# A change to a kernel

A Trainium2 kernel in Tile. Each change is traced through the code before it is run; then its result is given, and at the end why.

## The inputs

From the reference program:

~~~python
D_MODEL = 1024
BATCH = 1
SEQ = 512
DEPTH = 1
PLE_DIM = 256
HEAD_DIM = 64
BRANCH_WIDTH = D_MODEL // 2
N_BRANCHES = 3
NSA_HEADS = BRANCH_WIDTH // HEAD_DIM
NSA_KV_GROUPS = 2
NSA_HPG = NSA_HEADS // NSA_KV_GROUPS
NSA_KV_WIDTH = NSA_KV_GROUPS * HEAD_DIM
NSA_GATE_WIDTH = 3 * NSA_HEADS
CMP_BLOCK = 32
CMP_STRIDE = 16
CMP_HIDDEN = 2 * HEAD_DIM
SEL_BLOCK = 64
SEL_TOPK = 16
WINDOW = 512
Q_BLOCK = 128
SG_GROUPS = 8
SG_CHUNK = 128
RWKV_HEADS = BRANCH_WIDTH // HEAD_DIM
DECAY_LORA = 64
AAA_LORA = 64
RK_SHIFT_WIDTH = 3 * BRANCH_WIDTH + DECAY_LORA + AAA_LORA
IN_SIZES = (BRANCH_WIDTH, 6 * NSA_KV_WIDTH, NSA_GATE_WIDTH, BRANCH_WIDTH,
            BRANCH_WIDTH, BRANCH_WIDTH, BRANCH_WIDTH,
            RK_SHIFT_WIDTH, BRANCH_WIDTH, N_BRANCHES * D_MODEL)
N_IN = 7 * BRANCH_WIDTH + 6 * NSA_KV_WIDTH + NSA_GATE_WIDTH + RK_SHIFT_WIDTH + N_BRANCHES * D_MODEL
NORM_EPS = 1e-6
LN_EPS = 1e-5
GN_EPS = 64e-5
MASK_NEG = -1e30
FORCE_BONUS = 1e4
~~~

The reference program's inputs, by name, type and shape:

~~~text
x: float32 [1, 512, 1024]
p: float32 [1, 1, 512, 256]
norm_g: float32 [1, 1024]
w_in: float32 [1, 1024, 9112]
cmp_w1: float32 [1, 2, 32, 64, 128]
cmp_w2: float32 [1, 2, 128, 64]
cmp_pe: float32 [1, 2, 32, 64]
sg_ln_g: float32 [1, 512]
sg_ln_b: float32 [1, 512]
sg_w: float32 [1, 8, 128, 128]
sg_b: float32 [1, 8, 128]
rk_mu: float32 [1, 1664]
rk_w0: float32 [1, 512]
rk_w2: float32 [1, 64, 512]
rk_a0: float32 [1, 512]
rk_a2: float32 [1, 64, 512]
rk_kk: float32 [1, 8, 64]
rk_ka: float32 [1, 8, 64]
rk_rk: float32 [1, 8, 64]
rk_lnx_g: float32 [1, 512]
rk_lnx_b: float32 [1, 512]
w_branch: float32 [1, 3, 512, 1024]
w_o: float32 [1, 1024, 1024]
ple_norm_g: float32 [1, 1024]
w_ple_gate: float32 [1, 1024, 1024]
w_ple_proj: float32 [1, 256, 1024]
final_norm_g: float32 [1024]
~~~

## The kernel

This version passes the check below. Parts that the changes do not touch are left out, as marked.

~~~python
import math
from contextlib import ExitStack
import concourse.bass as bass
import concourse.tile as tile
from concourse import mybir
from concourse.masks import make_identity
from concourse._compat import with_exitstack
F32 = mybir.dt.float32
R = mybir.dt.float32r
BF = mybir.dt.bfloat16
AF = mybir.ActivationFunctionType
OP = mybir.AluOpType
AX = mybir.AxisListType
PSUM = bass.MemoryType.PSUM
NEG = -1e30
WE, NR, NH, NL = 560, 4, 5, 5
NG = 6
XL = "GV"
XB = 4
XP = 3
KL = "V"
KCA = 3
BS = 3
BO = 1
BP = 2
PS = "VVSG"
ATT = (3, 2, 1, 0)
HOLD = (-1,) * 12 + (3, 4, 5, 6)
CH = {("nz", 3): 7, ("nz", 2): 5}
C0 = math.exp(-0.5)
O_NQ, O_NKC, O_NVC, O_NKS, O_NVS, O_NKW, O_NVW = 0, 512, 640, 768, 896, 1024, 1152
O_NZ, O_SU, O_SV, O_SZ, O_RS, O_RZ, O_MG = 1304, 1816, 2328, 2840, 3352, 5016, 5528
def f(ap):
    return ap.bitcast(F32)
@with_exitstack
def hybrid_kernel(ctx, tc, x, p, norm_g, w_in, cmp_w1, cmp_w2, cmp_pe, sg_ln_g, sg_ln_b, sg_w, sg_b,
# ... lines 37 to 39 left out
    V, S, G, PE, SY = nc.vector, nc.scalar, nc.gpsimd, nc.tensor, nc.sync
# ... lines 41 to 43 left out
    const = ctx.enter_context(tc.tile_pool(name="const", bufs=1))
    wp = ctx.enter_context(tc.tile_pool(name="wp", bufs=2))
    kp_ctx = ExitStack()
    keep = kp_ctx.enter_context(tc.tile_pool(name="keep", bufs=1))
    pmm = ctx.enter_context(tc.tile_pool(name="pmm", bufs=2, space=PSUM))
    def mm(o, a, b, start, stop, **kw):
        return PE.matmul(o, a, b, start=start, stop=stop, **kw).ins
    ph_ = {"l": V}
    def wload(segs, nk):
        n = sum(s[2] for s in segs)
        m = nk * n
        raw = wp.tile([128, WE], F32, tag="wr", name="wr", bufs=NR)
        h = wp.tile([128, WE], R, tag="wh", name="wh", bufs=NH)
        l = wp.tile([128, WE], R, tag="wl", name="wl", bufs=NL)
        v = raw[:, :m].rearrange("p (k n) -> p k n", n=n)
        o = 0
        for w, c0, cn, k0 in segs:
            SY.dma_start(v[:, :, o:o + cn], w.rearrange("(k p) c -> p k c", p=128)[:, k0:k0 + nk, c0:c0 + cn])
            o += cn
        S.copy(h[:, :m], raw[:, :m])
        ph_["l"].tensor_tensor(l[:, :m], raw[:, :m], f(h[:, :m]), OP.subtract)
        return (h[:, :m].rearrange("p (k n) -> p k n", n=n), l[:, :m].rearrange("p (k n) -> p k n", n=n))
    def wparts(segs, nk):
        per = WE // sum(s[2] for s in segs)
        hs, ls = [], []
        for k0 in range(0, nk, per):
            kn = min(per, nk - k0)
            h, l = wload([(w, c0, cn, k0) for w, c0, cn in segs], kn)
            for k in range(kn):
                hs.append(h[:, k, :])
                ls.append(l[:, k, :])
        return hs, ls
    ident = const.tile([128, 128], F32, name="ident")
    make_identity(nc, ident)
    identb = const.tile([128, 128], BF, name="identb")
    V.tensor_copy(identb, ident)
    trib = const.tile([128, 128], BF, name="trib")
    G.memset(trib, 0.0)
    G.affine_select(out=trib, in_=trib, pattern=[[-1, 128]], compare_op=OP.is_ge, fill=NEG, base=0,
                    channel_multiplier=1)
    cmask = const.tile([128, 4, 32], F32, name="cmask")
    G.memset(cmask, 0.0)
    G.affine_select(out=cmask, in_=cmask, pattern=[[128, 4], [-16, 32]], compare_op=OP.is_ge, fill=NEG,
                    base=-31, channel_multiplier=1)
    rowm = const.tile([128, 1], F32, name="rowm")
    G.memset(rowm, 1.0)
    G.affine_select(out=rowm, in_=rowm, pattern=[[0, 1]], compare_op=OP.is_ge, fill=0.0, base=-31,
                    channel_multiplier=1)
    gmask = const.tile([128, 2, 64], F32, name="gmask")
    G.memset(gmask, 1.0)
    for r in (0, 64):
        for ar in range(2):
            G.affine_select(out=gmask[r:r + 64, ar, :], in_=gmask[r:r + 64, ar, :], pattern=[[1, 64]],
                            compare_op=OP.is_ge, fill=0.0, base=ar - 1, channel_multiplier=-1)
    smask = const.tile([128, 8, 64], F32, name="smask")
    G.memset(smask, 1.0)
    G.memset(smask[:, :, 0:1], 0.0)
    tri = const.tile([128, 128], F32, name="tri")
    G.memset(tri, 1.0)
    G.affine_select(out=tri, in_=tri, pattern=[[1, 128]], compare_op=OP.is_ge, fill=0.0, base=0,
                    channel_multiplier=-1)
    mhalf = const.tile([128, 32], F32, name="mhalf")
    G.memset(mhalf, -0.5)
    bones = const.tile([128, 128], F32, name="bones")
    G.memset(bones, 0.0)
    G.memset(bones[0:64, 0:64], 1.0)
    G.memset(bones[64:128, 64:128], 1.0)
    hind = const.tile([128, 4, 8], F32, name="hind")
    G.memset(hind, 0.0)
# ... lines 113 to 115 left out
    ng8 = const.tile([8, 128], F32, name="ng8")
    ngp = const.tile([128, 8], F32, name="ngp")
    par = const.tile([128, 128], F32, name="par")
    pcol = {}
    def pc(nm, i=0, n=1):
        return par[:, pcol[nm] + i:pcol[nm] + i + n]
    hp_ctx = ExitStack()
    hp = hp_ctx.enter_context(tc.tile_pool(name="hp", bufs=1, side="right"))
    hH = hp.tile([128, 8, 512], R, name="hH")
    hL = hp.tile([128, 8, 512], R, name="hL")
    def fm_block(c0, n, evac, w=None, srcH=None, srcL=None, nk=8, pool=None):
        hs, ls = wparts([(w_in if w is None else w, c0, n)], nk)
        sH, sL = (hH, hL) if srcH is None else (srcH, srcL)
        ps = pmm.tile([128, 512], F32, tag="mm", name="mm_ps")
        for k in range(nk):
            mm(ps[:n], hs[k], sH[:, k, :], k == 0, False)
            mm(ps[:n], hs[k], sL[:, k, :], False, False)
            mm(ps[:n], ls[k], sH[:, k, :], False, k == nk - 1)
        evac(ps)
    def tm_chunk(segs, srcH, srcL, nk, evac):
        n = sum(s[2] for s in segs)
        hs, ls = wparts(segs, nk)
        for t in range(4):
            ts = slice(t * 128, (t + 1) * 128)
            ps = pmm.tile([128, 512], F32, tag="mm", name="mm_ps")
            for k in range(nk):
                mm(ps[:, :n], srcH[:, k, ts], hs[k], k == 0, False)
                mm(ps[:, :n], srcH[:, k, ts], ls[k], False, False)
                mm(ps[:, :n], srcL[:, k, ts], hs[k], False, k == nk - 1)
            evac(t, ps)
    hcp = []
    xp_ctx = ExitStack()
    xp = xp_ctx.enter_context(tc.tile_pool(name="xp", bufs=1))
    xps = xp_ctx.enter_context(tc.tile_pool(name="xps", bufs=XP, space=PSUM))
    xs_ = xp.tile([128, 4, 1024], F32, name="xs_")
    ssx = xp.tile([128, 4], F32, name="ssx")
    rsx = xp.tile([128, 4], F32, name="rsx")
# ... lines 153 to 156 left out
    pw = pw_ctx.enter_context(tc.tile_pool(name="pw", bufs=1, side="right"))
    prow = pw.tile([128, 128], F32, name="prow")
# ... lines 159 to 161 left out
    for nm, src in (("mu", rk_mu), ("w0", rk_w0), ("a0", rk_a0),
# ... lines 163 to 165 left out
        n = src.shape[1] // 128
        pls.append((prow[row:row + n, :], src[0].rearrange("(a b) -> a b", b=128)))
        pcol[nm] = row
        row += n
    pcol["pe"] = row
    for kv in range(2):
        for lh in range(2):
            pls.append((prow[row + kv * 16:row + kv * 16 + 16, lh * 64:lh * 64 + 64],
                        cmp_pe[0, kv, lh * 16:lh * 16 + 16, :]))
    row += 32
# ... lines 176 to 178 left out
        dr[nm] = tc.dram_tile([NG * 128 if nm == "sg" else 512, w], F32, name="dr_" + nm)
    ng_ps = xps.tile([128, 8], F32, tag="par", name="ng_ps", bufs=1)
    PE.transpose(ng_ps, ng8, ident[0:8, 0:8])
    V.tensor_copy(ngp, ng_ps)
    for t in range(4):
        ts = slice(t * 128, (t + 1) * 128)
        sqj = xp.tile([128, 1024], F32, tag="sqj", name="sqj", bufs=2)
        S.activation(sqj, xs_[:, t, :], AF.Square, accum_out=ssx[:, t:t + 1])
# ... lines 187 to 189 left out
        for a in range(2):
            ks = slice(4 * a, 4 * a + 4)
            ps = xps.tile([128, 4, 128], F32, tag="xt", name="xt_ps")
            for k in range(4):
                PE.transpose(ps[:, k, :], xs_[:, t, (4 * a + k) * 128:(4 * a + k + 1) * 128], ident)
            tg = xp.tile([128, 4, 128], F32, tag="tg", name="tg", bufs=XB)
            V.tensor_tensor(tg, ps, ngp[:, 4 * a:4 * a + 4].unsqueeze(2).to_broadcast([128, 4, 128]), OP.mult)
            hcp.append(S.copy(hH[:, ks, ts], tg).ins)
            (V if XL[a] == "V" else G).tensor_tensor(hL[:, ks, ts], tg, f(hH[:, ks, ts]), OP.subtract)
    xp_ctx.close()
    AR = keep.tile([128, 2, 4, 512], F32, name="AR")
    kt_, rt = AR[:, 0], AR[:, 1]
    vt = keep.tile([128, 4, 512], F32, name="vt")
    ph_["l"] = V if KL == "V" else G
    st_ctx = ExitStack()
    stp = st_ctx.enter_context(tc.tile_pool(name="stp", bufs=2))
    kcst = const.tile([128, 2, 2, 32], R, name="kcst")
    vcst = const.tile([32, 2, 128], R, name="vcst")
    cp_ctx = ExitStack()
    cpp = cp_ctx.enter_context(tc.tile_pool(name="cpp", bufs=1))
    cps = cp_ctx.enter_context(tc.tile_pool(name="cps", bufs=1, space=PSUM))
    kc2 = cpp.tile([128, 2, 2, 512], F32, name="kc2")
# ... lines 212 to 214 left out
    for half in range(2):
        c0 = half * 256
        for kv in range(2):
            hs, ls = wkc[kv]
            ps = pmm.tile([128, 512], F32, tag="mm", name="mm_ps")
            for k in range(8):
                mm(ps[:, :256], hs[k], hH[:, k, c0:c0 + 256], k == 0, False)
                mm(ps[:, :256], hs[k], hL[:, k, c0:c0 + 256], False, False)
                mm(ps[:, :256], ls[k], hH[:, k, c0:c0 + 256], False, k == 7)
            sh = 16 if half else 0
            with tc.issue_after(hcp[-1]):
                for g in range(2):
                    S.copy(kc2[0:64, kv, g, c0:c0 + 256], ps[g * 64:g * 64 + 64, :256])
                    S.copy(kc2[64:128, kv, g, c0 - sh:c0 + 240], ps[g * 64:g * 64 + 64, 16 - sh:256])
    for o, i in pls:
        SY.dma_start(o, i)
    pp_ps = cps.tile([128, 128], F32, tag="par", name="par_ps")
    PE.transpose(pp_ps, prow, ident)
    V.tensor_copy(par, pp_ps)
    pw_ctx.close()
    hw = const.tile([128, 3, 4], F32, name="hw")
# ... lines 236 to 238 left out
    omu = const.tile([128, 13], F32, name="omu")
    V.tensor_scalar(omu, pc("mu", 0, 13), -1.0, 1.0, op0=OP.mult, op1=OP.add)
    kam = const.tile([128, 4], F32, name="kam")
    V.tensor_scalar(kam, hw[:, 2, :], -1.0, 1.0, op0=OP.mult, op1=OP.add)
    ph_["l"] = G
    w2t = cpp.tile([128, 2, 128], F32, name="w2t")
    for kv in range(2):
        for d in range(2):
            SY.dma_start(w2t[:, kv, d * 64:d * 64 + 64], cmp_w2[0, kv])
    for kv in range(2):
        w1t = cpp.tile([128, 16, 128], F32, tag="w1t", name="w1t", bufs=2)
        for lh in range(2):
            SY.dma_start(w1t[lh * 64:lh * 64 + 64], cmp_w1[0, kv, lh * 16:lh * 16 + 16].rearrange("l d h -> d l h"))
        blk = cpp.tile([128, 16, 64], F32, tag="blk", name="blk", bufs=2)
        src = kc2[:, kv].rearrange("p g (n l) -> p l (g n)", l=16)
        V.tensor_tensor(blk, src, pc("pe", kv * 16, 16).unsqueeze(2).to_broadcast([128, 16, 64]), OP.add)
        hid = cps.tile([64, 128], F32, tag="hid", name="hid")
        for l in range(16):
            mm(hid, blk[:, l, :], w1t[:, l, :], l == 0, l == 15)
        th = cpp.tile([64, 128], F32, tag="th", name="th")
        S.activation(th, hid, AF.Tanh, scale=0.5)
        V.scalar_tensor_tensor(th, th, 1.0, hid, op0=OP.add, op1=OP.mult)
        slp = cps.tile([128, 64], F32, tag="slp", name="slp")
        PE.transpose(slp, th, ident[0:64, 0:64])
        sl = cpp.tile([128, 64], F32, tag="sl", name="sl")
        V.tensor_copy(sl, slp)
        if kv == 0:
            pk = cps.tile([128, 64], F32, tag="pk", name="pk")
            mm(pk, w2t[:, 0, :], sl, True, True)
            pk2 = pk.rearrange("p (g n) -> p g n", g=2)
            S.activation(kcst[:, :, 0, :], pk2, AF.Copy, scale=0.5)
            V.scalar_tensor_tensor(kcst[:, :, 1, :], pk2, 0.5, f(kcst[:, :, 0, :]), op0=OP.mult, op1=OP.subtract)
        else:
            for g in range(2):
                pk = cps.tile([32, 64], F32, tag="pk", name="pk")
                mm(pk, sl[:, g * 32:g * 32 + 32], w2t[:, 1, 0:64], True, True)
                S.activation(vcst[:, g, 0:64], pk, AF.Copy, scale=0.5)
                V.scalar_tensor_tensor(vcst[:, g, 64:128], pk, 0.5, f(vcst[:, g, 0:64]),
                                       op0=OP.mult, op1=OP.subtract)
    sh_ctx = ExitStack()
    shp = sh_ctx.enter_context(tc.tile_pool(name="shp", bufs=1, side="right"))
    wla = shp.tile([128, 512], F32, name="wla")
    Sb = [shp.tile([128, 513], F32, name=f"Sb{i}") for i in range(2)]
# ... lines 282 to 284 left out
    def rs_block(b):
        def ev_s(ps):
            sb = Sb[nsb[0] % 2]
            nsb[0] += 1
            S.activation(sb[:, 1:513], ps, AF.Copy, scale=pc("mu", b))
            o = (rt, kt_, vt)[b // 4][:, b % 4, :] if b < 12 else wla
            V.scalar_tensor_tensor(o, ps, omu[:, b:b + 1], sb[:, 0:512], op0=OP.mult, op1=OP.add)
        fm_block(O_RS + 128 * b, 128, ev_s)
# ... lines 293 to 296 left out
    rp = rk_ctx.enter_context(tc.tile_pool(name="rp", bufs=1))
    Gt = rp.tile([128, 2, 4, 8, 2, 64], F32, name="Gt")
    SV = rp.tile([128, 8, 2, 4, 64], F32, name="SV")
    BKt = rp.tile([128, 8, 4, 2, 64], F32, name="BKt")
    Dt = rp.tile([128, 4, 8], F32, name="Dt")
# ... lines 302 to 304 left out
    pr = pr_ctx.enter_context(tc.tile_pool(name="pr", bufs=1))
    rps = pr_ctx.enter_context(tc.tile_pool(name="rps", bufs=1, space=PSUM))
    w2H = pr.tile([128, 2, 512], R, name="w2H")
    w2L = pr.tile([128, 512], R, name="w2L")
    wlS = pr.tile([128, 2, 512], R, name="wlS")
    wtan = S.activation(wla[0:64], wla[0:64], AF.Tanh).ins
    for i, src in ((0, rk_w2), (1, rk_a2)):
        a, o = (slice(0, 64), slice(64, 128)) if i == 0 else (slice(64, 128), slice(0, 64))
        w2r = pr.tile([128, 520], F32, tag="t", name="w2r", bufs=9)
        SY.dma_start(w2r[0:64, 0:512], src[0])
        SY.dma_start(w2r[64:128, 0:512], src[0])
        with tc.issue_after(wtan):
            S.copy(w2H[:, i, :], w2r[:, 0:512])
        V.tensor_tensor(w2L[a], w2r[a, 0:512], f(w2H[a, i, :]), OP.subtract)
        S.copy(wlS[a, i, :], wla[a])
        V.tensor_tensor(wlS[o, i, :], wla[a], f(wlS[a, i, :]), OP.subtract)
    ss_ps = rps.tile([128, 4, 8], F32, tag="g", name="ss_ps", bufs=2)
    sqs = []
    for q in range(4):
        sq = pr.tile([128, 520], F32, tag="t", name="sq", bufs=9)
        S.activation(sq[:, 0:512], kt_[:, q, :], AF.Square, scale=pc("kk", q))
        sqs.append(sq)
    for t in range(4):
        for q in range(4):
            mm(ss_ps[:, t, :], sqs[q][:, t * 128:(t + 1) * 128], hind[:, q, :], q == 0, q == 3)
    rin = pr.tile([128, 4, 8], F32, name="rin")
    V.tensor_scalar(rin, ss_ps, 1e-24, None, op0=OP.max)
    G.tensor_tensor(rin, rin, mhalf.rearrange("p (a b) -> p a b", b=8), OP.pow)
    hi = pr.tile([40, 4, 128], R, name="hi")
    rT = pr.tile([40, 512], R, name="rT")
    V.memset(f(hi), 0.0)
    V.memset(f(rT), 0.0)
    hi_ps = rps.tile([8, 4, 128], F32, tag="g", name="hi_ps", bufs=2)
    for q in range(4):
        PE.transpose(hi_ps[:, q, :], hind[:, q, :], ident)
    S.copy(hi[0:8], hi_ps)
    S.copy(hi[32:40], hi_ps)
    rT_ps = rps.tile([8, 512], F32, tag="g", name="rT_ps", bufs=2)
    for t in range(4):
        PE.transpose(rT_ps[:, t * 128:(t + 1) * 128], rin[:, t, :], ident)
    S.copy(rT[0:8], rT_ps)
    V.tensor_tensor(rT[32:40], rT_ps, f(rT[0:8]), OP.subtract)
    for q in range(4):
        rs_block(q)
        rs_block(8 + q)
        ps = rps.tile([128, 4, 128], F32, tag="y0", name="v_ps")
        for t in range(4):
            PE.transpose(ps[:, t, :], vt[:, q, t * 128:(t + 1) * 128], ident)
        for u in range(2):
            S.copy(SV[64:128, u:8:2, 0, q], ps[u * 64:u * 64 + 64, :, 0:64])
            S.copy(SV[0:64, u:8:2, 1, q], ps[u * 64:u * 64 + 64, :, 64:128])
        def tl(nm, shape=(128, 520)):
            a = pr.tile([128, 520], F32, tag="t", name=nm, bufs=9)
            return a[:, 0:512] if shape[1] == 520 else a.rearrange("p (c t) -> p c t", t=65)
        zw = rps.tile([128, 512], F32, tag="ch", name="zw", bufs=2)
        mm(zw, w2H[:, 0, q * 128:(q + 1) * 128], wlS[:, 0, :], True, False)
        mm(zw, w2L[0:64, q * 128:(q + 1) * 128], wlS[0:64, 0, :], False, True)
        sig = tl("sig")
        S.activation(sig, zw, AF.Tanh, scale=0.5, bias=hw[:, 0, q:q + 1])
        V.tensor_scalar(sig, sig, 0.5, 0.5, op0=OP.mult, op1=OP.add)
        cum = tl("cum")
        V.tensor_tensor_scan(cum, smask.rearrange("p a b -> p (a b)"), sig, 0.0, op0=OP.mult, op1=OP.add)
        E1 = tl("E1", (128, 8, 65))
        G.memset(E1[:, :, 0:1], 1.0)
# ... lines 369 to 371 left out
        S.activation(E2, cum, AF.Exp, scale=C0)
        G.tensor_copy(Dt[:, q, :], E1[:, :, 64])
        za = rps.tile([128, 512], F32, tag="ch", name="za", bufs=2)
        mm(za, w2H[:, 1, q * 128:(q + 1) * 128], wlS[:, 1, :], True, False)
        mm(za, w2L[64:128, q * 128:(q + 1) * 128], wlS[64:128, 1, :], False, True)
        ta = tl("ta")
        S.activation(ta, za, AF.Tanh, scale=0.5, bias=hw[:, 1, q:q + 1])
        m1 = tl("m1")
        V.tensor_scalar(m1, ta, hw[:, 2, q:q + 1], kam[:, q:q + 1], op0=OP.mult, op1=OP.add)
        V.tensor_scalar(ta, ta, 0.5, 0.5, op0=OP.mult, op1=OP.add)
        ri = rps.tile([128, 512], F32, tag="ch", name="ri", bufs=2)
        mm(ri, hi[:, q, :], rT, True, True)
        kkn = tl("kkn")
        V.scalar_tensor_tensor(kkn, kt_[:, q, :], pc("kk", q), ri, op0=OP.mult, op1=OP.mult)
# ... lines 386 to 389 left out
        bk = pr.tile([128, 8, 3, 64], F32, tag="bk", name="bk")
# ... lines 391 to 395 left out
        bor = pr.tile([128, 128], F32, tag="bor", name="bor")
        V.tensor_scalar(bor, bones, pc("rk", q), None, op0=OP.mult)
        bo = rps.tile([128, 512], F32, tag="g", name="bo", bufs=2)
        mm(bo, bor, m1, True, True)
        V.tensor_tensor(vt[:, q, :], bo, vt[:, q, :], OP.mult)
        for e in range(2):
            r0 = e * 64
            for c0 in (0, 4):
                ps = rps.tile([128, 4, 2, 64], F32, tag="g", name="g_ps", bufs=2)
                for c in range(c0, c0 + 4):
                    cs = slice(c * 64, c * 64 + 64)
                    st = bk[r0:r0 + 64, c, e:e + 2, :].rearrange("p s t -> p (s t)")
                    mm(ps[:, c - c0], st, AR[r0:r0 + 64, :, q, cs], True, True)
                V.tensor_tensor(Gt[:, e, q, c0:c0 + 4], ps,
                                gmask.unsqueeze(1).to_broadcast([128, 4, 2, 64]), OP.mult)
        for c0 in (0, 4):
            ps = rps.tile([128, 4, 128], F32, tag="y1", name="bk_ps")
            for c in range(c0, c0 + 4):
                PE.transpose(ps[:, c - c0, :], bk[:, c, 0:2].rearrange("p s t -> p (s t)"), ident)
            S.copy(BKt[:, c0:c0 + 4, q, 0, :], ps[:, :, 0:64])
            S.copy(BKt[0:64, c0:c0 + 4, q, 1, :], ps[64:128, :, 64:128])
            S.copy(BKt[64:128, c0:c0 + 4, q, 1, :], ps[0:64, :, 64:128])
    pr_ctx.close()
    sh_ctx.close()
    ch_ctx = ExitStack()
    iv = ch_ctx.enter_context(tc.tile_pool(name="iv", bufs=1))
    rps = ch_ctx.enter_context(tc.tile_pool(name="rps2", bufs=1, space=PSUM))
    XT = iv.tile([128, 32, 64], F32, name="XT")
    G.memset(XT, 0.0)
    iv_ctx = ExitStack()
    iv1 = iv_ctx.enter_context(tc.tile_pool(name="iv1", bufs=1))
    Ml = iv1.tile([128, 32, 32], F32, name="Ml")
    Xl = iv1.tile([128, 32, 32], F32, name="Xl")
    tmp = iv1.tile([128, 1024], F32, name="itmp")
    X11 = tmp.rearrange("p (a b) -> p a b", b=32)
    Tt = Ml
    def pview(Q):
        e, blk = Q // 2, Q % 2
        return Gt[32 * Q:32 * Q + 32, e, :, :, 0, 32 * blk:32 * blk + 32].rearrange("p q c t -> p t (q c)")
    for Q in range(4):
        V.transpose(Ml[32 * Q:32 * Q + 32], pview(Q))
    G.memset(Xl, 0.0)
    G.memset(Xl.rearrange("p a b -> p (a b)")[:, 0:1024:33], 1.0)
    for s in range(31):
        n, j = 31 - s, s + 1
        tv = tmp[:, :n * j].rearrange("p (a b) -> p a b", b=j)
        V.tensor_tensor(tv, Ml[:, s + 1:32, s:s + 1].to_broadcast([128, n, j]),
                        Xl[:, s:s + 1, 0:j].to_broadcast([128, n, j]), OP.mult)
        V.tensor_tensor(Xl[:, s + 1:32, 0:j], Xl[:, s + 1:32, 0:j], tv, OP.add)
    for Q in range(4):
        blk = Q % 2
        rs = slice(32 * Q, 32 * Q + 32)
        V.transpose(XT[rs, :, 32 * blk:32 * blk + 32].rearrange("p a t -> p t a"), Xl[rs])
        if blk == 0:
            V.transpose(X11[rs].rearrange("p a t -> p t a"), Xl[rs].rearrange("p t s -> p s t"))
    iv_ps = [rps.tile([128, 16, 32], F32, tag=f"y{a}", name="iv_ps") for a in range(2)]
    for e in range(2):
        a = slice(e * 64, e * 64 + 32)
        o = slice(e * 64 + 32, e * 64 + 64)
        for m in range(32):
            mm(iv_ps[m // 16][o, m % 16, :], Gt[a, e, m // 8, m % 8, 0, 32:64], X11[a, m, :], True, True)
        for w in range(2):
            (S.copy if e else V.tensor_copy)(Tt[o, 16 * w:16 * w + 16, :], iv_ps[w][o])
    for e in range(2):
        a = slice(e * 64, e * 64 + 32)
        o = slice(e * 64 + 32, e * 64 + 64)
        for m in range(32):
            mm(iv_ps[m // 16][a, m % 16, :], Tt[o, m, :], XT[o, m, 32:64], True, True)
        for w in range(2):
            (S.copy if e else V.tensor_copy)(XT[a, 16 * w:16 * w + 16, 32:64], iv_ps[w][a])
    for c0, c1 in ((0, 1), (1, 3), (3, 8)):
        for e in range(2):
            rs = slice(e * 64, e * 64 + 64)
            S.copy(Gt[rs, e, :, c0:c1, 0, :], kt_[rs, :, c0 * 64:c1 * 64].rearrange("p q (c t) -> p q c t", t=64))
    iv_ctx.close()
    canch = []
    own = [slice(0, 64), slice(64, 128)]
    for c in range(8):
        cs = slice(c * 64, c * 64 + 64)
        u = c % 2
        ur = slice(u * 64, u * 64 + 64)
        if u == 0:
            Yp = [rps.tile([128, 4, 64], F32, tag=f"y{e}", name="Yp") for e in range(2)]
        r_ps = rps.tile([128, 4, 64], F32, tag="ch", name="r_ps", bufs=2)
# ... lines 480 to 486 left out
        r_sb = iv.tile([128, 4, 64], F32, tag="r_sb", name="r_sb", bufs=2)
        S.copy(r_sb, r_ps)
        u_ps = rps.tile([128, 4, 64], F32, tag="ch", name="u_ps", bufs=2)
# ... lines 490 to 494 left out
        if c < 7:
            s_ps = rps.tile([128, 4, 64], F32, tag="ch", name="st_ps", bufs=2)
# ... lines 497 to 499 left out
            tn = iv.tile([128, 4, 64], F32, tag="tn", name="tn", bufs=2)
# ... lines 501 to 514 left out
        if u == 1:
            t = c // 2
            ts = slice(t * 128, (t + 1) * 128)
            mu = iv.tile([128, 4, 2], F32, tag="mu", name="mu", bufs=2)
            yc = iv.tile([128, 4, 2, 64], F32, tag="yc", name="yc", bufs=2)
# ... lines 520 to 525 left out
            ysq = iv.tile([128, 4, 2, 64], F32, tag="ysq", name="ysq", bufs=1)
            S.activation(ysq, yc, AF.Square)
            va = iv.tile([128, 4, 2], F32, tag="va", name="va", bufs=2)
# ... lines 529 to 532 left out
            ps = rps.tile([128, 4, 128], F32, tag="g", name="yt_ps")
# ... lines 534 to 538 left out
    for nm, off in (("su", O_SU), ("sv", O_SV)):
        for hf in range(2):
            def ev_t(t, ps, nm=nm, hf=hf):
                st = stp.tile([128, 512], F32, tag="st", name="st")
                if nm == "sz":
                    S.activation(st[:, 0:256], ps[:, 0:256], AF.Tanh, scale=0.5)
                    V.scalar_tensor_tensor(st[:, 0:256], st[:, 0:256], 1.0, ps[:, 0:256], op0=OP.add, op1=OP.mult)
                else:
                    S.copy(st[:, 0:256], ps[:, 0:256])
                SY.dma_start(dr[nm][t * 128:(t + 1) * 128, hf * 256:hf * 256 + 256], st[:, 0:256])
            tm_chunk([(w_in, off + 256 * hf, 256)], hH, hL, 8, ev_t)
    for m in range(NG):
        def ev_m(ps, m=m):
            st = stp.tile([128, 512], F32, tag="st", name="st")
            S.activation(st, ps, AF.Tanh, scale=0.5)
            SY.dma_start(dr["sg"][m * 128:(m + 1) * 128, :], st)
# ... lines 555 to 558 left out
    for nm, off in (("sz", O_SZ),):
        for hf in range(2):
            def ev_t(t, ps, nm=nm, hf=hf):
                st = stp.tile([128, 512], F32, tag="st", name="st")
                if nm == "sz":
                    S.activation(st[:, 0:256], ps[:, 0:256], AF.Tanh, scale=0.5)
                    V.scalar_tensor_tensor(st[:, 0:256], st[:, 0:256], 1.0, ps[:, 0:256], op0=OP.add, op1=OP.mult)
                else:
                    S.copy(st[:, 0:256], ps[:, 0:256])
                SY.dma_start(dr[nm][t * 128:(t + 1) * 128, hf * 256:hf * 256 + 256], st[:, 0:256])
            tm_chunk([(w_in, off + 256 * hf, 256)], hH, hL, 8, ev_t)
    sg_ctx = ExitStack()
    sp = sg_ctx.enter_context(tc.tile_pool(name="sp", bufs=2))
    z0 = sp.tile([128, 512], F32, tag="z", name="z0", bufs=1)
    lng = sp.tile([128, 512], F32, tag="lng", name="lng", bufs=1)
    lnb = sp.tile([128, 512], F32, tag="lnb", name="lnb", bufs=1)
    SY.dma_start(lng, sg_ln_g.to_broadcast([128, 512]))
    SY.dma_start(lnb, sg_ln_b.to_broadcast([128, 512]))
    us = sp.tile([128, 4, 512], F32, tag="us", name="us", bufs=1)
    wsT = sp.tile([128, 8, 128], F32, tag="wsT", name="wsT", bufs=1)
    for a in range(2):
        wsr = us[:, a].rearrange("p (g t) -> p g t", g=4)
        SY.dma_start(wsr, sg_w[0, 4 * a:4 * a + 4].rearrange("g t s -> t g s"))
        ps = rps.tile([128, 4, 128], F32, tag="s", name="ws_ps")
# ... lines 583 to 585 left out
    vn = sp.tile([128, 4, 512], F32, tag="vn", name="vn", bufs=1)
    mv = sp.tile([128, 4, 2], F32, tag="mv", name="mv", bufs=1)
    for t in range(4):
# ... lines 589 to 591 left out
        bs = sp.tile([128, 6], F32, tag="bs", name="bs", bufs=1)
        V.bn_stats(bs, vn[:, t, :])
        V.bn_aggr(mv[:, t, :], bs)
    rs4 = sp.tile([128, 4], F32, tag="rs4", name="rs4", bufs=1)
# ... lines 596 to 601 left out
    for g in range(8):
        ps = rps.tile([128, 4, 64], F32, tag="s", name="mx_ps")
# ... lines 604 to 611 left out
    for q in range(4):
        ps = rps.tile([128, 512], F32, tag="s", name="ut_ps")
# ... lines 614 to 617 left out
    for nm, off in (("rz", O_RZ), ("nz", O_NZ)):
        for q in range(4):
            def ev_z(ps, nm=nm, q=q):
                st = stp.tile([128, 512], F32, tag="st", name="st")
                S.activation(st, ps, AF.Tanh, scale=0.5)
                V.scalar_tensor_tensor(st, st, 1.0, ps, op0=OP.add, op1=OP.mult)
                SY.dma_start(dr[nm][q * 128:(q + 1) * 128, :], st)
# ... lines 625 to 633 left out
    yp = yp_ctx.enter_context(tc.tile_pool(name="yp", bufs=2, side="right"))
    nsaY = yp.tile([128, 4, 512], F32, name="nsaY", bufs=1)
    def ytiles():
        return (yp.tile([128, 4, 512], R, tag="ysH", name="ysH"), yp.tile([128, 4, 512], R, tag="ysL", name="ysL"))
    def split(h, l, src, sc):
        S.activation(h, src, AF.Copy, scale=sc)
        V.scalar_tensor_tensor(l, src, sc, f(h), op0=OP.mult, op1=OP.subtract)
    zp_ctx = ExitStack()
    zp = zp_ctx.enter_context(tc.tile_pool(name="zp", bufs=4))
    y1H, y1L = ytiles()
    for q in range(4):
        zs = zp.tile([128, 512], F32, tag="z", name="zs")
# ... lines 646 to 648 left out
    for q in range(4):
        zs = zp.tile([128, 512], F32, tag="z", name="zs")
# ... lines 651 to 656 left out
    nsa = nsa_ctx.enter_context(tc.tile_pool(name="nsa", bufs=1, side="right"))
    qst = nsa.tile([128, 4, 2, 512], R, name="qst")
    kst = [nsa.tile([128, 2, 2, 512], R, name=f"kst{b}") for b in range(2)]
    vst = nsa.tile([128, 4, 2, 2, 128], R, name="vst")
    gate = nsa.tile([128, 4, 24], F32, name="gate")
    def ev_v(t, ps):
        pv = ps[:, 0:256].rearrange("p (b g d) -> p b g d", b=2, g=2)
        S.copy(vst[:, t, :, :, 0:64], pv)
        V.tensor_tensor(vst[:, t, :, :, 64:128], pv, f(vst[:, t, :, :, 0:64]), OP.subtract)
        S.activation(gate[:, t, :], ps[:, 256:280], AF.Tanh, scale=0.5)
        V.tensor_scalar(gate[:, t, :], gate[:, t, :], 0.5, 0.5, op0=OP.mult, op1=OP.add)
    tm_chunk([(w_in, O_NVS, 128), (w_in, O_NVW, 152)], hH, hL, 8, ev_v)
    for q in range(4):
        def ev_q(ps, q=q):
            S.activation(qst[0:64, q, 0, :], ps[0:64], AF.Copy, scale=0.125)
            S.activation(qst[64:128, q, 1, :], ps[64:128], AF.Copy, scale=0.125)
            V.scalar_tensor_tensor(qst[64:128, q, 0, :], ps[0:64], 0.125, f(qst[0:64, q, 0, :]),
                                   op0=OP.mult, op1=OP.subtract)
            V.scalar_tensor_tensor(qst[0:64, q, 1, :], ps[64:128], 0.125, f(qst[64:128, q, 1, :]),
                                   op0=OP.mult, op1=OP.subtract)
        fm_block(O_NQ + 128 * q, 128, ev_q)
    for b in range(2):
        def ev_k(ps, b=b):
            K = kst[b]
            for g in range(2):
                a, o = (slice(0, 64), slice(64, 128)) if g == 0 else (slice(64, 128), slice(0, 64))
                S.copy(K[a, g, 0, :], ps[a])
                S.copy(K[o, g, 0, :], ps[a])
                V.tensor_tensor(K[a, g, 1, :], ps[a], f(K[a, g, 0, :]), OP.subtract)
                V.tensor_tensor(K[o, g, 1, :], ps[a], f(K[a, g, 0, :]), OP.subtract)
        fm_block((O_NKS, O_NKW)[b], 128, ev_k)
    gp = ctx.enter_context(tc.tile_pool(name="gp", bufs=2))
    macc = gp.tile([128, 8, 512], F32, name="macc", bufs=1)
    def merge(b, yH, yL, first, fin, after=()):
        for m in range(8):
          with ExitStack() as es:
            if m < len(after) and after[m] is not None:
                es.enter_context(tc.issue_after(after[m]))
            sg = gp.tile([128, 512], F32, tag="sg", name="sg")
# ... lines 696 to 699 left out
            def ev_b(ps):
                if first:
                    V.scalar_tensor_tensor(macc[:, m, :], sg, 1.0, ps, op0=OP.add, op1=OP.mult)
                else:
                    V.scalar_tensor_tensor(sg, sg, 1.0, ps, op0=OP.add, op1=OP.mult)
                    G.tensor_tensor(macc[:, m, :], macc[:, m, :], sg, OP.add)
                fin(m)
            fm_block(m * 128, 128, ev_b, w_branch[b], yH, yL, 4)
    at_ctx = ExitStack()
    ap_ = at_ctx.enter_context(tc.tile_pool(name="att", bufs=2, side="right"))
    aps = at_ctx.enter_context(tc.tile_pool(name="aps", bufs=1, space=PSUM))
    anch = []
    for i in ATT:
        isl = slice(i * 128, (i + 1) * 128)
        W = (i + 1) * 128
        sc = aps.tile([128, 8, 64], F32, tag="pt", name="sc_c", bufs=BP)
        for h in range(8):
            mm(sc[:, h, :], qst[:, h // 2, h % 2, isl], kcst[:, h // 4].rearrange("p a n -> p (a n)"), True, True)
        pcm = ap_.tile([128, 8, 32], F32, tag="pcm", name="pcm")
        mx8 = ap_.tile([128, 8], F32, tag="mx8", name="mx8")
        sm8 = ap_.tile([128, 8], F32, tag="sm8", name="sm8")
        V.tensor_tensor(pcm, sc[:, :, 0:32], cmask[:, i:i + 1, :].to_broadcast([128, 8, 32]), OP.add)
        V.tensor_tensor(pcm, sc[:, :, 32:64], pcm, OP.add)
        V.tensor_reduce(mx8, pcm, axis=AX.X, op=OP.max)
        V.tensor_tensor(pcm, pcm, mx8.unsqueeze(2).to_broadcast([128, 8, 32]), OP.subtract)
        S.activation(pcm, pcm, AF.Exp)
        V.tensor_reduce(sm8, pcm, axis=AX.X, op=OP.add)
        V.reciprocal(sm8, sm8)
        gv = gate[:, i, :].rearrange("p (h b) -> p b h", b=3)
        if i == 0:
            V.scalar_tensor_tensor(sm8, sm8, rowm, gv[:, 0, :], op0=OP.mult, op1=OP.mult)
        else:
            V.tensor_tensor(sm8, sm8, gv[:, 0, :], OP.mult)
        V.tensor_tensor(pcm, pcm, sm8.unsqueeze(2).to_broadcast([128, 8, 32]), OP.mult)
        for g in range(2):
            o_ps = aps.tile([128, 512], F32, tag="o", name="o_ps", bufs=BO)
            first = True
            for b in range(2):
                P = ap_.tile([128, 4, 512], F32, tag="P", name="P")
                mx = ap_.tile([128, 4], F32, tag="mx", name="mx")
                sm = ap_.tile([128, 4], F32, tag="sm", name="sm")
                for hh in range(4):
                    h = g * 4 + hh
                    s_ps = aps.tile([128, 512], F32, tag="s", name="s_ps", bufs=BS)
                    qs = qst[:, h // 2, h % 2, isl]
                    mm(s_ps[:, :W], qs, kst[b][:, g, 0, :W], True, False)
                    mm(s_ps[:, :W], qs, kst[b][:, g, 1, :W], False, False)
                    mm(s_ps[:, i * 128:W], identb, trib, False, True)
                    V.tensor_reduce(mx[:, hh:hh + 1], s_ps[:, :W], axis=AX.X, op=OP.max, negate=True)
                    S.activation(P[:, hh, :W], s_ps[:, :W], AF.Exp, bias=mx[:, hh:hh + 1],
                                 accum_out=sm[:, hh:hh + 1])
                V.reciprocal(sm, sm)
                V.tensor_tensor(sm, sm, gv[:, 1 + b, g * 4:g * 4 + 4], OP.mult)
                for hh in range(4):
                    if PS[hh] == "S":
                        S.activation(P[:, hh, :W], P[:, hh, :W], AF.Copy, scale=sm[:, hh:hh + 1])
                    else:
                        (G if PS[hh] == "G" else V).tensor_scalar(P[:, hh, :W], P[:, hh, :W], sm[:, hh:hh + 1],
                                                                  None, op0=OP.mult)
                for kt in range(i + 1):
                    p_ps = aps.tile([128, 512], F32, tag="pt", name="p_ps", bufs=BP)
                    for hh in range(4):
                        PE.transpose(p_ps[:, hh * 128:hh * 128 + 128], P[:, hh, kt * 128:kt * 128 + 128], ident)
                    ph = ap_.tile([128, 512], R, tag="ph", name="ph", bufs=3)
                    pl = ap_.tile([128, 512], R, tag="pl", name="pl", bufs=3)
                    S.copy(ph, p_ps)
                    V.tensor_tensor(pl, p_ps, f(ph), OP.subtract)
                    mm(o_ps, vst[:, kt, b, g, :], ph, first, False)
                    first = False
                    mm(o_ps[0:64], vst[:, kt, b, g, 0:64], pl, False, False)
            p_ps = aps.tile([128, 512], F32, tag="pt", name="p_ps", bufs=BP)
            for hh in range(4):
                PE.transpose(p_ps[0:32, hh * 128:hh * 128 + 128], pcm[:, g * 4 + hh, :], ident)
            ph = ap_.tile([128, 512], R, tag="ph", name="ph", bufs=3)
            pl = ap_.tile([128, 512], R, tag="pl", name="pl", bufs=3)
            S.copy(ph[0:32], p_ps[0:32])
            V.tensor_tensor(pl[0:32], p_ps[0:32], f(ph[0:32]), OP.subtract)
            mm(o_ps[0:64], vcst[:, g, 0:64], pl[0:32], False, False)
            anch.append(mm(o_ps, vcst[:, g, :], ph[0:32], False, True))
            ot = ap_.tile([64, 512], F32, tag="ot", name="ot", bufs=1)
            S.copy(ot, o_ps[64:128])
            o4 = o_ps.rearrange("p (a e t) -> p a e t", a=2, e=2)
            t4 = ot.rearrange("p (a e t) -> p a e t", a=2, e=2)
            for e in range(2):
# ... lines 784 to 786 left out
    nsa_ctx.close()
    hold = [None if h < 0 else anch[h] for h in HOLD]
    merge(1, y1H, y1L, True, lambda m: None, hold[:8])
    merge(2, y2H, y2L, False, lambda m: None, hold[8:])
    y0H, y0L = ytiles()
    for q in range(4):
        zs = gp.tile([128, 512], F32, tag="sg", name="zs")
# ... lines 794 to 796 left out
    mp = ctx.enter_context(tc.tile_pool(name="mp", bufs=1))
    mH = mp.tile([128, 8, 512], R, name="mH")
    mL = mp.tile([128, 8, 512], R, name="mL")
    ep = ctx.enter_context(tc.tile_pool(name="ep", bufs=1))
    x1 = ep.tile([128, 4, 1024], F32, name="x1")
    pp = ep.tile([128, 4, 1024], F32, name="pp")
    fg = ep.tile([128, 1024], F32, name="fg")
    for t in range(4):
        S.dma_start(x1[:, t, :], x[t * 128:(t + 1) * 128, :])
    S.dma_start(fg, final_norm_g.unsqueeze(0).to_broadcast([128, 1024]))
    def fin(m):
        split(mH[:, m, :], mL[:, m, :], macc[:, m, :], 0.5)
    merge(0, y0H, y0L, False, fin)
    yp_ctx.close()
    hp_ctx.close()
    eps = ctx.enter_context(tc.tile_pool(name="eps", bufs=2, space=PSUM))
    e2 = ctx.enter_context(tc.tile_pool(name="e2", bufs=1, side="right"))
    for cc in range(4):
        def ev_o(t, ps, cc=cc):
            V.tensor_tensor(x1[:, t, cc * 256:cc * 256 + 256], ps[:, 0:256], x1[:, t, cc * 256:cc * 256 + 256],
                            OP.add)
        tm_chunk([(w_o, cc * 256, 256)], mH, mL, 8, ev_o)
    hT2 = e2.tile([128, 8, 512], R, name="hT2")
    lT2 = e2.tile([128, 8, 512], R, name="lT2")
    s1 = e2.tile([128, 4], F32, name="s1")
    s2 = e2.tile([128, 4, 4], F32, name="s2")
    s3 = e2.tile([128, 4], F32, name="s3")
    for t in range(4):
        ts = slice(t * 128, (t + 1) * 128)
        sqj = e2.tile([128, 1024], F32, tag="sqj", name="sqj")
        S.activation(sqj, x1[:, t, :], AF.Square, accum_out=s1[:, t:t + 1])
# ... lines 828 to 830 left out
        for a in range(2):
            ps = eps.tile([128, 4, 128], F32, tag="tp", name="x1_ps")
            for k in range(4):
                PE.transpose(ps[:, k, :], x1[:, t, (4 * a + k) * 128:(4 * a + k + 1) * 128], ident)
            tg = e2.tile([128, 4, 128], F32, tag="tg", name="tg", bufs=2)
            V.tensor_tensor(tg, ps, pc("ple_g", 4 * a, 4).unsqueeze(2).to_broadcast([128, 4, 128]), OP.mult)
            S.copy(hT2[:, 4 * a:4 * a + 4, ts], tg)
            V.tensor_tensor(lT2[:, 4 * a:4 * a + 4, ts], tg, f(hT2[:, 4 * a:4 * a + 4, ts]), OP.subtract)
    pt = e2.tile([128, 4, 256], F32, name="pt")
    SY.dma_start(pt, p.rearrange("(t q) d -> q t d", q=128))
    pH = e2.tile([128, 2, 512], R, name="pH")
    pL = e2.tile([128, 2, 512], R, name="pL")
    for k in range(2):
        ps = eps.tile([128, 512], F32, tag="pt", name="pt_ps")
# ... lines 845 to 851 left out
    for cc in range(4):
        cs = slice(cc * 256, cc * 256 + 256)
        def ev_g(t, ps, cc=cc, cs=cs):
            gt = e2.tile([128, 256], F32, tag="gt", name="gt", bufs=2)
# ... lines 856 to 858 left out
            sq = e2.tile([128, 256], F32, tag="sq", name="sq", bufs=2)
# ... lines 860 to 876 left out
_INS = ['x', 'p', 'norm_g', 'w_in', 'cmp_w1', 'cmp_w2', 'cmp_pe', 'sg_ln_g', 'sg_ln_b', 'sg_w', 'sg_b',
        'rk_mu', 'rk_w0', 'rk_w2', 'rk_a0', 'rk_a2', 'rk_kk', 'rk_ka', 'rk_rk', 'rk_lnx_g', 'rk_lnx_b',
        'w_branch', 'w_o', 'ple_norm_g', 'w_ple_gate', 'w_ple_proj', 'final_norm_g']
_OUT_SHAPE = (1, 512, 1024)
def kernel(**inputs):
# ... lines 882 to 886 left out
    for name in _INS:
        a = np.ascontiguousarray(inputs[name])
        arrays[f"in_{name}_dram"] = a
        args.append(nc.dram_tensor(f"in_{name}_dram", a.shape, mybir.dt.from_np(a.dtype),
                                   kind="ExternalInput").ap())
    args.append(nc.dram_tensor("out_0_dram", _OUT_SHAPE, F32, kind="ExternalOutput").ap())
# ... lines 893 to 897 left out
~~~

## The check

Each version is built for the chip and then run in the instruction-level simulator with its race detector on. The run must end, and the outputs must be finite and agree with the reference within bounds. A version can fail by a data race, a semaphore race, a deadlock, NaN or inf, wrong values, a read of memory that it has not written, or a refusal by the build. The simulator fills memory that was never written with NaN and refuses most reads of bytes that still belong to an earlier tile. Tile gives a tile its slot at its first write; tiles of one tag take their slots in the order in which the code first writes them, while other ready work may be reordered; a deadlock over slots is found when the kernel is built. The race detector takes semaphore waits and drains, with what follows from them, as order. Queue order serves between TensorE's matmuls and transposes, except in the row-tile case below; on another engine it does not order a compute instruction's write after an earlier compute instruction's read, whatever the distance. It also counts as data races, when nothing orders them, two engines on one PSUM bank and 32-partition quadrant, reads included; two matmuls from different row tiles of one tiling mode into one bank and quadrant; and two Pool instructions in which different Q7 cores both read or both write the same 16 partitions, the cores being counted from each operand's start partition. A wait on an engine's compute instruction covers its earlier compute instructions. Most reads of SBUF or PSUM bytes last written under another tensor's name are refused, padding included.

## Change 1, to the kernel above

~~~diff
--- before.py
+++ after.py
@@ -13,7 +13,7 @@
 AX = mybir.AxisListType
 PSUM = bass.MemoryType.PSUM
 NEG = -1e30
-WE, NR, NH, NL = 560, 4, 5, 5
+WE, NR, NH, NL = 512, 4, 5, 5
 NG = 6
 XL = "GV"
 XB = 4
@@ -204,7 +204,11 @@
     st_ctx = ExitStack()
     stp = st_ctx.enter_context(tc.tile_pool(name="stp", bufs=2))
     kcst = const.tile([128, 2, 2, 32], R, name="kcst")
-    vcst = const.tile([32, 2, 128], R, name="vcst")
+    vcst = const.tile([128, 2, 128], R, name="vcst")
+    hm = const.tile([128, 4], F32, name="hm")
+    G.memset(hm, 0.0)
+    for hh in range(4):
+        G.memset(hm[32 * hh:32 * hh + 32, hh:hh + 1], 1.0)
     cp_ctx = ExitStack()
     cpp = cp_ctx.enter_context(tc.tile_pool(name="cpp", bufs=1))
     cps = cp_ctx.enter_context(tc.tile_pool(name="cps", bufs=1, space=PSUM))
@@ -260,18 +264,20 @@
         V.scalar_tensor_tensor(th, th, 1.0, hid, op0=OP.add, op1=OP.mult)
         slp = cps.tile([128, 64], F32, tag="slp", name="slp")
         PE.transpose(slp, th, ident[0:64, 0:64])
-        sl = cpp.tile([128, 64], F32, tag="sl", name="sl")
-        V.tensor_copy(sl, slp)
+        sl = cpp.tile([128, 2, 4, 32], F32, tag="sl", name="sl")
         if kv == 0:
+            sl = sl[:, 0, 0:2, :].rearrange("p g n -> p (g n)")
+            V.tensor_copy(sl, slp)
             pk = cps.tile([128, 64], F32, tag="pk", name="pk")
             mm(pk, w2t[:, 0, :], sl, True, True)
             pk2 = pk.rearrange("p (g n) -> p g n", g=2)
             S.activation(kcst[:, :, 0, :], pk2, AF.Copy, scale=0.5)
             V.scalar_tensor_tensor(kcst[:, :, 1, :], pk2, 0.5, f(kcst[:, :, 0, :]), op0=OP.mult, op1=OP.subtract)
         else:
+            V.tensor_copy(sl, slp.rearrange("p (g n) -> p g n", g=2).unsqueeze(2).to_broadcast([128, 2, 4, 32]))
             for g in range(2):
-                pk = cps.tile([32, 64], F32, tag="pk", name="pk")
-                mm(pk, sl[:, g * 32:g * 32 + 32], w2t[:, 1, 0:64], True, True)
+                pk = cps.tile([128, 64], F32, tag="pk", name="pk")
+                mm(pk, sl[:, g].rearrange("p a n -> p (a n)"), w2t[:, 1, 0:64], True, True)
                 S.activation(vcst[:, g, 0:64], pk, AF.Copy, scale=0.5)
                 V.scalar_tensor_tensor(vcst[:, g, 64:128], pk, 0.5, f(vcst[:, g, 0:64]),
                                        op0=OP.mult, op1=OP.subtract)
@@ -305,7 +311,7 @@
     pr = pr_ctx.enter_context(tc.tile_pool(name="pr", bufs=1))
     rps = pr_ctx.enter_context(tc.tile_pool(name="rps", bufs=1, space=PSUM))
     w2H = pr.tile([128, 2, 512], R, name="w2H")
-    w2L = pr.tile([128, 512], R, name="w2L")
+    w2L = pr.tile([128, 2, 512], R, name="w2L")
     wlS = pr.tile([128, 2, 512], R, name="wlS")
     wtan = S.activation(wla[0:64], wla[0:64], AF.Tanh).ins
     for i, src in ((0, rk_w2), (1, rk_a2)):
@@ -315,7 +321,7 @@
         SY.dma_start(w2r[64:128, 0:512], src[0])
         with tc.issue_after(wtan):
             S.copy(w2H[:, i, :], w2r[:, 0:512])
-        V.tensor_tensor(w2L[a], w2r[a, 0:512], f(w2H[a, i, :]), OP.subtract)
+        V.tensor_tensor(w2L[:, i, :], w2r[:, 0:512], f(w2H[:, i, :]), OP.subtract)
         S.copy(wlS[a, i, :], wla[a])
         V.tensor_tensor(wlS[o, i, :], wla[a], f(wlS[a, i, :]), OP.subtract)
     ss_ps = rps.tile([128, 4, 8], F32, tag="g", name="ss_ps", bufs=2)
@@ -330,8 +336,8 @@
     rin = pr.tile([128, 4, 8], F32, name="rin")
     V.tensor_scalar(rin, ss_ps, 1e-24, None, op0=OP.max)
     G.tensor_tensor(rin, rin, mhalf.rearrange("p (a b) -> p a b", b=8), OP.pow)
-    hi = pr.tile([40, 4, 128], R, name="hi")
-    rT = pr.tile([40, 512], R, name="rT")
+    hi = pr.tile([128, 4, 128], R, name="hi")
+    rT = pr.tile([128, 512], R, name="rT")
     V.memset(f(hi), 0.0)
     V.memset(f(rT), 0.0)
     hi_ps = rps.tile([8, 4, 128], F32, tag="g", name="hi_ps", bufs=2)
@@ -358,7 +364,7 @@
             return a[:, 0:512] if shape[1] == 520 else a.rearrange("p (c t) -> p c t", t=65)
         zw = rps.tile([128, 512], F32, tag="ch", name="zw", bufs=2)
         mm(zw, w2H[:, 0, q * 128:(q + 1) * 128], wlS[:, 0, :], True, False)
-        mm(zw, w2L[0:64, q * 128:(q + 1) * 128], wlS[0:64, 0, :], False, True)
+        mm(zw, w2L[:, 0, q * 128:(q + 1) * 128], wlS[:, 0, :], False, True)
         sig = tl("sig")
         S.activation(sig, zw, AF.Tanh, scale=0.5, bias=hw[:, 0, q:q + 1])
         V.tensor_scalar(sig, sig, 0.5, 0.5, op0=OP.mult, op1=OP.add)
@@ -373,7 +379,7 @@
         G.tensor_copy(Dt[:, q, :], E1[:, :, 64])
         za = rps.tile([128, 512], F32, tag="ch", name="za", bufs=2)
         mm(za, w2H[:, 1, q * 128:(q + 1) * 128], wlS[:, 1, :], True, False)
-        mm(za, w2L[64:128, q * 128:(q + 1) * 128], wlS[64:128, 1, :], False, True)
+        mm(za, w2L[:, 1, q * 128:(q + 1) * 128], wlS[:, 1, :], False, True)
         ta = tl("ta")
         S.activation(ta, za, AF.Tanh, scale=0.5, bias=hw[:, 1, q:q + 1])
         m1 = tl("m1")
@@ -398,15 +404,16 @@
         bo = rps.tile([128, 512], F32, tag="g", name="bo", bufs=2)
         mm(bo, bor, m1, True, True)
         V.tensor_tensor(vt[:, q, :], bo, vt[:, q, :], OP.mult)
-        for e in range(2):
-            r0 = e * 64
-            for c0 in (0, 4):
-                ps = rps.tile([128, 4, 2, 64], F32, tag="g", name="g_ps", bufs=2)
-                for c in range(c0, c0 + 4):
-                    cs = slice(c * 64, c * 64 + 64)
+        for c0 in (0, 4):
+            gps = [rps.tile([128, 4, 2, 64], F32, tag="g", name="g_ps", bufs=2) for e in range(2)]
+            for c in range(c0, c0 + 4):
+                cs = slice(c * 64, c * 64 + 64)
+                for e in range(2):
+                    r0 = e * 64
                     st = bk[r0:r0 + 64, c, e:e + 2, :].rearrange("p s t -> p (s t)")
-                    mm(ps[:, c - c0], st, AR[r0:r0 + 64, :, q, cs], True, True)
-                V.tensor_tensor(Gt[:, e, q, c0:c0 + 4], ps,
+                    mm(gps[e][:, c - c0], st, AR[r0:r0 + 64, :, q, cs], True, True)
+            for e in range(2):
+                V.tensor_tensor(Gt[:, e, q, c0:c0 + 4], gps[e],
                                 gmask.unsqueeze(1).to_broadcast([128, 4, 2, 64]), OP.mult)
         for c0 in (0, 4):
             ps = rps.tile([128, 4, 128], F32, tag="y1", name="bk_ps")
@@ -767,15 +774,18 @@
                     mm(o_ps, vst[:, kt, b, g, :], ph, first, False)
                     first = False
                     mm(o_ps[0:64], vst[:, kt, b, g, 0:64], pl, False, False)
-            p_ps = aps.tile([128, 512], F32, tag="pt", name="p_ps", bufs=BP)
-            for hh in range(4):
-                PE.transpose(p_ps[0:32, hh * 128:hh * 128 + 128], pcm[:, g * 4 + hh, :], ident)
+            pc_ps = aps.tile([128, 128], F32, tag="pt", name="pc_ps", bufs=BP)
+            PE.transpose(pc_ps, pcm[:, 4 * g:4 * g + 4, :].rearrange("p h n -> p (h n)"), ident)
+            pd = ap_.tile([128, 4, 128], F32, tag="pd", name="pd", bufs=1)
             ph = ap_.tile([128, 512], R, tag="ph", name="ph", bufs=3)
             pl = ap_.tile([128, 512], R, tag="pl", name="pl", bufs=3)
-            S.copy(ph[0:32], p_ps[0:32])
-            V.tensor_tensor(pl[0:32], p_ps[0:32], f(ph[0:32]), OP.subtract)
-            mm(o_ps[0:64], vcst[:, g, 0:64], pl[0:32], False, False)
-            anch.append(mm(o_ps, vcst[:, g, :], ph[0:32], False, True))
+            V.tensor_tensor(pd, pc_ps.unsqueeze(1).to_broadcast([128, 4, 128]),
+                            hm.unsqueeze(2).to_broadcast([128, 4, 128]), OP.mult)
+            pd2 = pd.rearrange("p h t -> p (h t)")
+            S.copy(ph, pd2)
+            G.tensor_tensor(pl, pd2, f(ph), OP.subtract)
+            mm(o_ps[0:64], vcst[:, g, 0:64], pl, False, False)
+            anch.append(mm(o_ps, vcst[:, g, :], ph, False, True))
             ot = ap_.tile([64, 512], F32, tag="ot", name="ot", bufs=1)
             S.copy(ot, o_ps[64:128])
             o4 = o_ps.rearrange("p (a e t) -> p a e t", a=2, e=2)
~~~

### Trace

1. Hunks in order.
 - `WE` goes from 560 to 512. This sizes the `wr`, `wh` and `wl` tiles and sets `per` in `wparts`. NR=4, NH=5 and NL=5 stay.
 - `vcst` goes from 32 to 128 partitions. A new const tile `hm` [128,4] gets five Pool memsets.
 - `sl` becomes [128,2,4,32]. The kv=0 branch uses a 64-column view, and kv=1 copies each block four times. `pk` becomes [128,64] in both branches.
 - `w2L` becomes [128,2,512], written for all partitions per i. The zw and za matmuls use K=128.
 - `hi` and `rT` go from 40 to 128 partitions.
 - The Gram loop swaps its order: two `g` PSUM tiles are open together and the matmuls alternate e=0, e=1.
 - The compressed attention tail uses one 128x128 transpose, a masked expansion `pd`, a ScalarE copy to `ph`, a Pool subtract to `pl`, and K=128 matmuls.

2. `WE`. The deciding line is `per = WE // sum(s[2] for s in segs)`, followed by `for k0 in range(0, nk, per)`, with one `wload` per trip. Each `wload` requests one tile each of `wr`, `wh` and `wl`.
 - `fm_block` with n=128: 560//128=4 and 512//128=4. With nk=8 there are 2 loads, unchanged.
 - `tm_chunk` with 256 columns: 560//256=2 and 512//256=2. There are 4 loads, unchanged.
 - `tm_chunk([(w_in, O_NVS, 128), (w_in, O_NVW, 152)], hH, hL, 8, ev_v)`: n=280. Before, 560//280=2, so 4 loads. After, 512//280=1, so 8 loads of m=280 columns each. The slice `raw[:, :m]` still fits 512 columns.

3. Do 8 loads fit 5 slots? `tm_chunk` calls `hs, ls = wparts(segs, nk)` first, so all eight `wh` and eight `wl` tiles are traced before any matmul of the chunk. Readers of tile k are `mm(ps[:, :n], srcH[:, k, ts], hs[k], ...)` and the two after it, for every t in 0..3. A tile is therefore released only after its t=3 matmuls.
 - Tiles h0..h4 take the five slots, once earlier weight tiles have been released.
 - h5 needs the slot of one of h0..h4, released only after that tile's matmul at t=3. The same holds for l5.
 - The t=0 group stops at k=5, because `hs[5]` has not been written.

4. Could the scheduler escape by running ready t=3 matmuls early? The t=3 matmuls write `ps`, tag `mm`, in pool `pmm` with `bufs=2`. Tiles of one tag are first written in code order: t=0 and t=1 take the two slots, and t=2 needs the slot of t=0 or of t=1. Such a slot comes free only after `evac(t, ps)`, which reads the group's tile after its k=7 matmul, since `ev_v` reads columns 0..280 of the full sum. t=3 likewise needs t=0 or t=1 evacuated.
 - The cycle: h5 write → release of one of h0..h4 → its t=3 matmul → `ps` for t=3 → evacuation of t=0 or t=1 → that group's k=5 matmul → h5 write.
 - Every edge is a slot or data dependency, so reordering of other ready work cannot break it. The two slots allow partial progress on t=0 and t=1 for k=0..4, and nothing beyond.
 - The left-out lines of `wload` do not bear on this: its tags, counts and writes to `h` and `l` are printed. Before the change, four tiles fitted within five, so no cycle existed.

5. `hm`, `vcst`, `sl`. `G.memset(hm, 0.0)` covers all rows, then each 32-row block sets its own column. Starts are 0, 32, 64 and 96. The overlaps are within one tile, and Tile tracks that write-after-write. For kv=1, `sl[:, g]` is 4 copies of 32 columns, so `pk` row a*32+n holds block n. The activation and the subtract write all 128 rows of `vcst`. For kv=0, the view `sl[:, 0, 0:2, :]` is 64 contiguous columns, all written by `V.tensor_copy(sl, slp)`. Nothing unwritten is read.

6. `w2L`. `w2r` is filled in both halves by two DMAs, and `w2H[:, i, :]` in full. `wlS[a]` holds the high part and `wlS[o]` the residual. The K=128 product adds low times residual, a tiny and more accurate term. The values stay right.

7. `hi` and `rT`. The memsets cover 128 rows, and rows outside 0:8 and 32:40 stay zero. Row bytes per partition are unchanged, so the widening adds no column space.

8. Gram loop. Do the two row tiles share a bank? `gps[0]` and `gps[1]` are separate tiles of [128,512] fp32, one bank each, with `bufs=2`, so the e=0 rows 0..63 and e=1 rows 64..127 write different banks. The PSUM notes in the Trainium skill call a collision only for the same bank and quadrant. For c0=4, each new tile waits for the multiply that evacuated the older one; both multiplies depend only on c0=0 matmuls. No cycle arises here.

9. Attention tail. The transpose of [128 queries, 4x32] gives row hh*32+n, column t. `pd[p,hh,t] = pc_ps[p,t]*hm[p,hh]` keeps only the matching head. Against the fourfold `vcst`, each head's 128 columns sum over its own 32 blocks, as before. VectorE reads a single PSUM operand here. The Pool subtract reads `pd2` and `f(ph)`, both in SBUF, which suits an engine that cannot reach PSUM. `pd` has one slot, released after the copy and the subtract, neither of which waits on a later `pd`.

10. Space. The three weight tags shrink by 48*4*(4+5+5)=2688 bytes. `w2L` adds 2048 in `pr`, `pd` adds 2048 in `att`, `sl` adds 768, and `hm` adds a few padded bytes. The growth is small and in different phases, and nothing here points to a refusal.

11. Weighing. The compute rewrites trace to correct values with no unordered access found. The slot cycle of steps 3 and 4 holds on every schedule and is met while the kernel is scheduled at build, before simulation. The forecast is a deadlock over the `wh`/`wl` slots in the 280-column chunk.

Verdict before the run: it deadlocks (chance of passing: 3 in 100).

### Result

The version deadlocked.

~~~text
DeadlockException: Deadlock detected!
Tile wh_3810 (needed by I-3814, InstTensorCopy from kernel.py::63) is waiting for a slot of tag 'wh' (without tag= or offset=, a tile's tag is its name) of pool 'wp' (bufs=5); all of that tag's slots are held by wh_3775, wh_3782, wh_3789, wh_3796, wh_3803.
Tile wr_3952 (needed by I-3955, InstDMACopy from kernel.py::61) is waiting for a slot of tag 'wr' (without tag= or offset=, a tile's tag is its name) of pool 'wp' (bufs=4); all of that tag's slots are held by wr_3809, wr_3816, wr_3823, wr_3946.
Tile mm_ps_3888 (needed by I-3889, InstMatmult from kernel.py::50) is waiting for a slot of tag 'mm' of pool 'pmm' (bufs=2); all of that tag's slots are held by mm_ps_3830, mm_ps_3859.
Tile sg_5429 (needed by I-5430, InstDMACopy from kernel.py::704) is waiting for a slot of tag 'sg' (without tag= or offset=, a tile's tag is its name) of pool 'gp' (bufs=2); all of that tag's slots are held by sg_5385, sg_5407.
If the tiles on a line above must be live at the same time, raise bufs= for their tag or give some of them another tag.
  line 903, in kernel: with tile.TileContext(nc, schedule_with_timeline_sim=True) as tc:
~~~

## Trying a fix

Steps 3 and 4 found it: wh_3810 is the sixth `wh` tile, behind wh_3775 to wh_3803; mm_ps_3888 is t=2's, behind mm_ps_3830 and mm_ps_3859. With `WE` kept at 512, the 280-column chunk must need at most five loads: two chunks, 128 and 152 columns.

~~~diff
--- before.py
+++ after.py
@@ -667,11 +667,13 @@
     vst = nsa.tile([128, 4, 2, 2, 128], R, name="vst")
     gate = nsa.tile([128, 4, 24], F32, name="gate")
-    def ev_v(t, ps):
-        pv = ps[:, 0:256].rearrange("p (b g d) -> p b g d", b=2, g=2)
-        S.copy(vst[:, t, :, :, 0:64], pv)
-        V.tensor_tensor(vst[:, t, :, :, 64:128], pv, f(vst[:, t, :, :, 0:64]), OP.subtract)
-        S.activation(gate[:, t, :], ps[:, 256:280], AF.Tanh, scale=0.5)
-        V.tensor_scalar(gate[:, t, :], gate[:, t, :], 0.5, 0.5, op0=OP.mult, op1=OP.add)
-    tm_chunk([(w_in, O_NVS, 128), (w_in, O_NVW, 152)], hH, hL, 8, ev_v)
+    for b in range(2):
+        def ev_v(t, ps, b=b):
+            pv = ps[:, 0:128].rearrange("p (g d) -> p g d", g=2)
+            S.copy(vst[:, t, b, :, 0:64], pv)
+            V.tensor_tensor(vst[:, t, b, :, 64:128], pv, f(vst[:, t, b, :, 0:64]), OP.subtract)
+            if b == 1:
+                S.activation(gate[:, t, :], ps[:, 128:152], AF.Tanh, scale=0.5)
+                V.tensor_scalar(gate[:, t, :], gate[:, t, :], 0.5, 0.5, op0=OP.mult, op1=OP.add)
+        tm_chunk([(w_in, (O_NVS, O_NVW)[b], (128, 152)[b])], hH, hL, 8, ev_v)
     for q in range(4):
         def ev_q(ps, q=q):
~~~

At 128 columns `per` is 4, so two loads; at 152 it is 3, so three loads of at most 456 columns. Both fit five slots, and every tile of a chunk can be written before its last group starts. The same columns reach `vst` and `gate`, and no tile grows. The remaining risk is a race elsewhere in the change that the deadlock hid, which the printed lines do not suggest. Chance of passing: 85 in 100.

The patched version passed the check.

The run confirms that splitting the 280-column chunk ends the slot deadlock with `WE` at 512 and the rest of the change in place; the patched version was not run on a chip. It is a cure. The cause's "must need at most five loads" is too strong: raising NH and NL to 8 would also break this cycle, though whether the space holds the added slots is not shown. Given up is the joint V evacuation: each t now has two groups.

## Why change 1 failed

A tag has only as many live tiles as its `bufs`. `wparts` returns every pair of a chunk before the first matmul, and each pair is read again for each t. With two `mm` slots the t=2 group waits for the full sum of t=0 or of t=1, so no pair is released until all are written, and the loads of one `tm_chunk` call must fit within NH and within NL. Before the change 560//280=2 gave four loads, within five slots; the width 560 protected these lines.

The trace in hindsight. The forecast was right; steps 2 to 4 decided it. Step 4 is wrong in speaking of left-out lines of `wload`: that function is printed whole, and nothing in the cycle rests on the slip. Step 1 says that `pk` becomes [128,64] in both branches; for kv=0 it had that shape already.

The failing run said nothing of the values or races in steps 5 to 10. The patched version carries those hunks unaltered and passed, so the check met no race, wrong value or space refusal in them together; none was tested alone.

To carry over. When a shared weight-tile width is reduced, recompute `per` and the number of loads for every segment list, and compare it with the `bufs` of the tag wherever all loads stay live until the last matmul group.
